# A change to a kernel

A Trainium2 kernel in Tile. Each change is traced through the code before it is run; then its result is given, and at the end why.

## The inputs

From the reference program:

~~~python
D_MODEL = 1024
BATCH = 1
SEQ = 128
DEPTH = 2
DEC_BATCH = 1
DEC_SEQ = 512
PAST_LEN = 128
GRID_W = 64
N_AH_LAYERS = (DEPTH + 1) // 2
N_ML_LAYERS = DEPTH // 2
A_HEADS = 4
A_KV_HEADS = 2
A_GROUP = A_HEADS // A_KV_HEADS
A_HEAD_DIM = 128
A_Q = A_HEADS * A_HEAD_DIM
A_KV = A_KV_HEADS * A_HEAD_DIM
Q_BLOCK = 128
ROPE_THETA = 10000.0
HY_CH = D_MODEL // 2
HY_BANDS = 8
HY_EMB = 1 + 2 * HY_BANDS
HY_W = 64
HY_TARGET = 1e-2
HY_FAST_PCT = 0.3
HY_SLOW_PCT = 1.5
HY_MAX_DECAY = math.log(HY_TARGET) / HY_FAST_PCT
HY_MIN_DECAY = math.log(HY_TARGET) / HY_SLOW_PCT
AH_IN = A_Q + 2 * A_KV + 3 * HY_CH
AH_OUT = A_Q + HY_CH
ML_HEADS = 8
ML_HEAD_DIM = D_MODEL // ML_HEADS
ML_W = ML_HEADS * ML_HEAD_DIM
ML_IN = 4 * ML_W + 4 * ML_HEADS
ML_CHUNK = 64
D_FF = 2816
NORM_EPS = 1e-6
NEG_BIG = -1e30
kernel_name = 'hybrid_diffusion_step'
~~~

The reference program's inputs, by name, type and shape:

~~~text
x_prompt: float32 [1, 128, 1024]
x_sample: float32 [1, 512, 1024]
cache_attn_k: float32 [1, 1, 128, 2, 128]
cache_attn_v: float32 [1, 1, 128, 2, 128]
state_mlstm_C: float32 [1, 1, 2, 8, 128, 128]
state_mlstm_n: float32 [1, 1, 2, 8, 128]
state_mlstm_m: float32 [1, 1, 2, 8]
c: float32 [1, 1024]
c_ctx: float32 [1024]
w_mod: float32 [2, 1024, 6144]
b_mod: float32 [2, 6144]
norm_mix_pre: float32 [2, 1024]
norm_mix_post: float32 [2, 1024]
norm_ffn_pre: float32 [2, 1024]
norm_ffn_post: float32 [2, 1024]
ffn_w_up: float32 [2, 1024, 5632]
ffn_conv_w: float32 [2, 3, 5632]
ffn_conv_b: float32 [2, 5632]
ffn_w_down: float32 [2, 2816, 1024]
ah_w_in: float32 [1, 1024, 2560]
ah_w_out: float32 [1, 1024, 1024]
attn_q_norm: float32 [1, 128]
attn_k_norm: float32 [1, 128]
hy_conv_w: float32 [1, 3, 1536]
hy_conv_b: float32 [1, 1536]
hy_w1: float32 [1, 17, 64]
hy_b1: float32 [1, 64]
hy_w2: float32 [1, 64, 64]
hy_b2: float32 [1, 64]
hy_w3: float32 [1, 64, 1024]
hy_b3: float32 [1, 1024]
hy_sin_freq: float32 [1, 2, 64]
hy_skip: float32 [1, 512]
ml_w_in: float32 [1, 1024, 4128]
ml_b_gates: float32 [1, 32]
ml_conv_w: float32 [1, 3, 2048]
ml_conv_b: float32 [1, 2048]
ml_head_norm: float32 [1, 1024]
ml_w_out: float32 [1, 1024, 1024]
~~~

## The kernel

This version passes the check below. Parts that the changes do not touch are left out, as marked.

~~~python
import math
from contextlib import ExitStack
import numpy as np
import concourse.bass as bass
import concourse.tile as tile
from concourse import mybir
from concourse._compat import with_exitstack
F32 = mybir.dt.float32
FR = mybir.dt.float32r
I32 = mybir.dt.int32
AF = mybir.ActivationFunctionType
ALU = mybir.AluOpType
AX = mybir.AxisListType
P = 128
D = 1024
KT = D // P
LS, LP = 512, 128
T = LS + LP
NTT = T // P
# ... lines 20 to 22 left out
HALVES = ((0, 1, 2), (3, 4))
# ... lines 24 to 27 left out
HC = 512
HE = 17
HW = 64
# ... lines 31 to 35 left out
for _name, _w in (
    ("g_mix0", 8), ("g_ffn0", 8), ("g_mix1", 8), ("g_ffn1", 8),
    ("fw0", 132), ("fb0", 44), ("fw1", 132), ("fb1", 44),
    ("hw", 36), ("hb", 12), ("hskip", 4),
    ("mw", 48), ("mb", 16), ("mnorm", 8), ("gb", 1), ("m0", 1),
    ("c", 16), ("hf0", 1), ("hb1", 1), ("hf1", 1), ("hb2", 1),
    ("idst", 40), ("comb", 2), ("bm0", 48), ("bm1", 48),
):
    VEC[_name] = (_n, _n + _w)
    _n += _w
NV = _n
def bc(ap, shape):
# ... lines 48 to 53 stand in the diff
        self.last = {}
        self.sides = []
        self.ready = set()
        self.cap = {"mm": 3, "aux": 2}
        self.slots = {k: [0.0] * n for k, n in self.cap.items()}
        self.fin = 0.0
        self.cold = 4500.0
        self.after = None
    @property
    def clock(self):
# ... lines 64 to 75 left out
    def avail(self, aps):
        t = 0.0
        for ap in aps:
            nm, bl = self.blocks(ap)
            w = self.wrote.get(nm)
            if w:
                t = max([t] + [w[q] for q in bl if q in w])
        return t
    def issue(self, eng, cost, outs, ins, lat=0.0):
        t = max(self.t[eng], self.avail(ins) + self.LAT)
        for o in outs + [i for i in ins if str(i.space) == bass.MemoryType.PSUM]:
            x = self.last.get(o.name)
            if x is not None and x[1] != eng:
# ... lines 89 to 101 left out
                w[q] = f
        for o in list(outs) + list(ins):
            x = self.last.get(o.name)
            if x is None or x[0] < f:
                self.last[o.name] = (f, eng)
# ... lines 107 to 116 stand in the diff
    def step(self, s):
        keep, self.fin = self.fin, 0.0
        s[2] = ()
        try:
            d = next(s[1])
        except StopIteration:
            self.sides = [x for x in self.sides if x is not s]
            self.fin = keep
            return
        s[0] = max(self.fin, s[0])
        if self.after is not None:
            s[0], self.after = max(self.clock, self.after), None
        if isinstance(d, (list, str)):
            s[2] = d
        elif d is not None:
            s[0] = self.clock + d
        self.fin = keep
    def pump(self):
        while True:
# ... lines 136 to 146 left out
        assert w is not None, [(x[1].__name__, x[2]) for x in self.sides]
        self.step(self.sides[n])
    def until(self, t):
        self.pump()
        while True:
            w, n = self.first()
            if w is None or w >= max(t, self.clock):
                return
            self.step(self.sides[n])
    def need(self, keys):
        for k in keys:
            while k not in self.ready:
                self.advance()
# ... lines 160 to 171 left out
    def gave(self, kind, ap):
        self.slots[kind].append(self.last[ap.name][0])
class Lane:
    def __init__(self, od, engine, key):
        self.od, self.engine, self.key = od, engine, key
# ... lines 177 to 190 left out
    def __getattr__(self, op):
        f = getattr(self.engine, op)
        def call(*args, **kw):
# ... lines 194 to 211 left out
            self.od.issue(self.key, self.cost(op, outs, ins), outs, ins)
            LOG.append((r.ins.name, self.key, self.od.t[self.key]))
# ... lines 214 to 217 left out
class Task:
    def __init__(self, run, src=None, prep=None, hold=False, keys=()):
        self.run, self.src, self.prep, self.hold, self.keys = run, src, prep, hold, keys
        self.w = None
class Bunch:
    def __init__(self, nc, od):
        self.tensor = nc.tensor
        self.vector, self.scalar = Lane(od, nc.vector, "DVE"), Lane(od, nc.scalar, "ACT")
        self.gpsimd, self.sync = Lane(od, nc.gpsimd, "POOL"), Lane(od, nc.sync, "SP")
@with_exitstack
def hybrid_step(ctx: ExitStack, tc: tile.TileContext, A: dict, O: dict):
    od = Order()
    nc = Bunch(tc.nc, od)
# ... lines 231 to 239 stand in the diff
    def const(shape, name, src=None, dt=F32):
        t = cst.tile(shape, dt, tag=name, name=name)
        if src is not None:
            nc.sync.dma_start(t, src)
        return t
    def page(name, dt=F32):
        return pp.tile([P, 648], dt, tag="pg", name=name)
    def row(name, dt=F32):
        return rp.tile([P, D], dt, tag="row", name=name)
    def small(name, n, dt=F32):
        return sp.tile([P, 8], dt, tag="sm", name=name)[:, :n]
    def mm(name):
        t = mmp.tile([P, 1024], F32, tag="mm", name=name)
        od.got("mm", t)
        return t
    def aux(name):
        t = auxp.tile([P, 512], F32, tag="aux", name=name)
        od.got("aux", t)
        return t
    def MM(out, lhsT, rhs, start=True, stop=True):
        r = nc.tensor.matmul(out, lhsT, rhs, start=start, stop=stop)
        n = 1
        for d in rhs.shape[1:]:
            n *= d
        t = max(107.0, n / 2.4 + 2.5)
        t = t if rhs.dtype == FR else max(214.0, 4 * n / 2.4 + 5.0)
        od.issue("PE", t, [out], [lhsT, rhs], 100.0)
        LOG.append((r.ins.name, "PE", od.t["PE"]))
    def TR(out, in_, idn=None):
        r = nc.tensor.transpose(out, in_, ident if idn is None else idn)
        od.issue("PE", 107.0, [out], [in_], 100.0)
        LOG.append((r.ins.name, "PE", od.t["PE"]))
# ... lines 272 to 275 left out
    def V(name, i=0, n=1, p0=0, p1=P):
        o = VEC[name][0]
        return vec[p0:p1, o + i : o + i + n]
    def split(h, l, src):
        nc.scalar.copy(h, src)
        nc.vector.tensor_tensor(l, src, h.bitcast(F32), op=ALU.subtract)
    def rsqrt(ss, n, scale, name, eps=EPS):
        v, y, a = small(name + "v", n), small(name + "y", n), small(name + "a", n)
        nc.vector.tensor_scalar(v, ss, scale, eps, op0=ALU.mult, op1=ALU.add)
        nc.vector.tensor_scalar(a.bitcast(I32), v.bitcast(I32), 1, None, op0=ALU.logical_shift_right)
        nc.vector.tensor_scalar(y.bitcast(I32), a.bitcast(I32), -1, RSQ, op0=ALU.mult, op1=ALU.add)
        for _ in range(3):
# ... lines 288 to 291 left out
    SPLIT3 = ((0, 0), (1, 0), (0, 1))
    def mm3(out, lhs, rhs, first=True, last=True):
# ... lines 294 to 305 left out
    def fm_task(src, act, name, evac, needs=()):
        def run(w):
            od.need(needs)
            od.take("mm")
            ps = mm(name)
            yield from fm_part(ps, w, act, 0)
            yield from fm_part(ps, w, act, 1)
            evac(ps[:, P : P + T])
            od.gave("mm", ps)
        return Task(run, src)
    def fm_head(specs, act, needs_a, needs_b):
        st = [None] * len(specs)
        def early(n):
            def run(w):
                od.need(needs_a)
                od.take("mm")
                st[n] = (mm(specs[n][1]), w)
                yield from fm_part(st[n][0], w, act, 0)
            return Task(run, specs[n][0], hold=True)
        def late(n):
            def run(_):
                od.need(needs_b)
                ps, w = st[n]
                yield from fm_part(ps, w, act, 1)
                specs[n][2](ps[:, P : P + T])
                od.gave("mm", ps)
                release()
            return Task(run)
# ... lines 334 to 358 stand in the diff
        w = lambda t: V(wname, t * nm + m)
        nc.scalar.activation(z[:, 0:T], ps, AF.Identity, bias=V(bname, m), scale=w(1))
        for a, b in ((0, LS), (LS, T)):
            nc.vector.scalar_tensor_tensor(
# ... lines 363 to 366 left out
    cs = const([P, KT, 4], "cs", dt=FR)
    sc = const([P, 16], "sc")
    nc.scalar.activation(sc, V("c", 0, 16), AF.Tanh, scale=0.5)
    nc.vector.scalar_tensor_tensor(sc, sc, 1.0, V("c", 0, 16), op0=ALU.add, op1=ALU.mult)
    nc.vector.tensor_scalar(sc, sc, 0.5, None, op0=ALU.mult)
    split(cs[:, :, 0:4:2], cs[:, :, 1:4:2], sc.rearrange("p (k s) -> p k s", s=2))
    mods = {}
    def mod_shift(l, s, pt, bias):
        m = const([P, KT, 2], f"mod_{l}{s}")
# ... lines 376 to 378 left out
        src = m if bias else pt3
# ... lines 380 to 385 left out
        mods[l, s] = m
        od.ready.add(("mod", l, s))
    def mod_early(l, s):
        st = {}
        def finish():
            r = st["r"]
            yield
            yield "aux"
            pt = aux(f"modt{l}{s}")
            for k in range(KT):
                MM(pt[:, 2 * k : 2 * k + 2], r[0:5, k * P : (k + 1) * P], V("comb", 0, 2, 0, 5))
            mod_shift(l, s, pt, False)
        def make(n, k):
            def run(w):
                if k == 0:
                    od.take("aux")
                    st["acc"] = aux(f"mod{l}{s}{n}")
                acc = st["acc"]
                od.until(od.avail(w))
                for j in range(2):
                    for q in range(2):
                        MM(acc[0:4, :], cs[:, 2 * k + j, :], w[q][:, j * 512 : j * 512 + 512],
                           k == 0 and j == 0 and q == 0, k == 3 and j == 1 and q == 1)
                if k == 3:
                    if n == 0:
                        st["r"] = row(f"modr{l}{s}")
                        nc.sync.dma_start(st["r"][4:5, :], A["b_mod"][l : l + 1, s * D : (s + 1) * D])
                    nc.scalar.copy(st["r"][0:4, n * 512 : n * 512 + 512], acc[0:4, :])
                    od.gave("aux", acc)
                    if n == 1:
                        od.spawn(finish())
                yield
# ... lines 418 to 425 stand in the diff
                yield "aux"
                pt = aux(f"modt{l}{s}")
                for k in range(KT):
                    for g in range(2):
                        MM(pt[:, 2 * k + g : 2 * k + g + 1], acc[g][:, k * P : (k + 1) * P], ones[:, 0:1])
                mod_shift(l, s, pt, True)
                return
            gain = row(f"modn{l}{s}")
            src = A["post_mix" if s == 2 else "post_ffn"][l : l + 1, :]
            nc.sync.dma_start(gain, src.broadcast_to([P, D]))
            for g in range(2):
                t = row(f"gate{l}{s}{g}")
                nc.sync.dma_start(t[0:1, :], A["b_mod"][l : l + 1, s * D : (s + 1) * D])
                for n in range(2):
                    c = slice(n * 512, n * 512 + 512)
                    yield "aux"
                    pb = aux(f"modb{l}{s}{g}{n}")
                    MM(pb, ones, acc[g][:, c], True, False)
                    MM(pb, ones[0:1, :], t[0:1, c], False, True)
                    nc.vector.tensor_tensor(t[:, c], pb, gain[:, c], op=ALU.mult)
# ... lines 446 to 480 stand in the diff
            else:
                nc.scalar.mul(xn[i], xs[i], r[:, j : j + 1])
        yield [("mod", l, s), ("mod", l, s + 1)]
        sh, gs = mods[l, s], mods[l, s + 1]
        for i in tiles:
            g = 0 if i < 4 else 1
            tk = slice(i * P, (i + 1) * P)
            od.side_after(xn[i])
            for b in range(2):
                yield "aux"
                ps = aux(f"{name}t{i}{b}")
                for q in range(4):
                    k = 4 * b + q
                    TR(ps[:, q * P : (q + 1) * P], xn[i][:, k * P : (k + 1) * P])
                y = page(f"{name}y{i}{b}")
                for q in range(4):
                    k = 4 * b + q
                    t = slice(q * P, (q + 1) * P)
                    nc.vector.tensor_scalar(y[:, t], ps[:, t], gs[:, k, g : g + 1], sh[:, k, g : g + 1],
                                            op0=ALU.mult, op1=ALU.add)
                od.gave("aux", ps)
                for q in range(4):
                    k = 4 * b + q
                    split(act[k][0][:, tk], act[k][1][:, tk], y[:, q * P : (q + 1) * P])
                yield 0
            od.ready.add((key, l, i))
    def boundary(pss, tiles, l, s, xs, nxt, name, key):
# ... lines 508 to 534 stand in the diff
    C3 = pi2 - C1 - C2
    PIB = float(np.nextafter(np.float32(np.pi), np.float32(0)))
    def sin_arg(ps, fname, bname, name):
        x = page(name + "x")[:HW, :T]
        k = page(name + "k")[:HW, :T]
        nc.vector.tensor_scalar(x, ps, V(bname, 0, 1, 0, HW), V(fname, 0, 1, 0, HW), op0=ALU.add, op1=ALU.mult)
# ... lines 541 to 546 left out
    def block(b):
        if b == 4:
            return slice(LS, T)
        t0 = (b // 2) + 2 * P * (b % 2)
        return slice(t0, t0 + 2 * P - 1, 2)
    hy = {}
# ... lines 553 to 573 stand in the diff
        src, wt = z[:HE], w[:HE, 0:HW]
        for n, (fn, bn) in enumerate((("hf0", "hb1"), ("hf1", "hb2"))):
            yield "mm"
            ps = mm(f"hyp{n}")
            MM(ps[:HW, 0:512], wt, src[:, 0:512])
            MM(ps[:HW, 512:T], wt, src[:, 512:T])
            x = sin_arg(ps[:HW, 0:T], fn, bn, f"hys{n}")
            od.gave("mm", ps)
            h = page(f"hyh{n}")
            nc.scalar.activation(h[:HW, :T], x, AF.Sin)
            src, wt = h[:HW], w[:HW, HW : 2 * HW]
# ... lines 585 to 587 left out
        c = slice(0, HC)
# ... lines 589 to 609 left out
        for ft in range(2):
            gc, gs = row(f"gc{ft}"), row(f"gs{ft}")
            yield from forward(ft, hs, hd, c, gc, gs, f"g{ft}")
            G.append((gc, gs))
        gp = row("gp")
        yield "mm"
        ps = mm("gpp")
        for q, s_ in enumerate((hs[4], hd[4])):
            MM(ps[:, q * 512 : q * 512 + 512], hy["dfp"][:, q * P : (q + 1) * P], s_[:, c])
        nc.scalar.copy(gp, ps)
        od.gave("mm", ps)
        hy["G"], hy["gp"] = G, gp
        od.ready.add("G")
    vx, vt, yv, mix = {}, {}, {}, {}
    def gated_value(i, z1, zv):
        vx[i] = page(f"vx{i}")
        nc.vector.tensor_tensor(vx[i][:, 0:T], z1[:, 0:T], zv[:, 0:T], op=ALU.mult)
        if not vt:
# ... lines 628 to 640 stand in the diff
        for q in range(2):
            nc.sync.dma_start(hy["dfi"][q], A["idft_s"][q])
        hy["dip"] = page("dip")
        nc.sync.dma_start(hy["dip"][:, 0:256], A["idft_p"])
# ... lines 645 to 677 stand in the diff
            nc.gpsimd.tensor_tensor(tq, vp[:, 512:1024], gp[:, v : v + 512], op=ALU.mult)
            nc.vector.tensor_tensor(yp[n], yp[n], tq, op=op)
        yield
        pend = None
        for hf in range(2):
            cols = slice(hf * 256, hf * 256 + 256)
            ab = [page(f"ab{hf}{q}")[:, 0:512] for q in range(4)]
            for ft in range(2):
                C, S = page(f"vc{ft}{hf}")[:, 0:512], page(f"vs{ft}{hf}")[:, 0:512]
                yield from forward(ft, vt, vt, cols, C, S, f"v{ft}{hf}")
# ... lines 688 to 696 left out
                a, b = slice(0, 256), slice(256, 512)
                o = slice(ft * 256, ft * 256 + 256)
                nc.vector.tensor_tensor(ab[0][:, o], m1[:, a], m1[:, b], op=ALU.add)
                nc.vector.tensor_tensor(ab[2][:, o], m1[:, a], m1[:, b], op=ALU.subtract)
                nc.vector.tensor_tensor(ab[1][:, o], C[:, a], C[:, b], op=ALU.subtract)
                nc.vector.tensor_tensor(ab[3][:, o], C[:, a], C[:, b], op=ALU.add)
                yield
            if hf == 0:
# ... lines 705 to 712 stand in the diff
        nc.gpsimd.tensor_tensor(vx[i][:, 0:T], z[:, 0:T], vx[i][:, 0:T], op=ALU.mult)
        mix[4 + i] = vx[i]
        od.ready.add(("mix", 4 + i))
    at = {}
    def attn_setup():
        at["rope"] = page("rope")[:, 0:512].rearrange("p (i a b) -> p i a b", i=4, a=2)
        nc.sync.dma_start(at["rope"], A["rope"])
        at["qkg"] = row("qkg")[:, 0:768].rearrange("p (a b) -> p a b", a=6)
        nc.sync.dma_start(at["qkg"], A["qk_gain"])
        at["T"] = [page(f"qkT{h}") for h in range(NH + 2)]
        at["kc"] = const([P, 2 * P], "kc", A["cache_kT"])
        at["vv"] = [page(f"vv{i}") for i in range(3)]
        at["v"] = [at["vv"][i // 2][:, (i % 2) * 256 : (i % 2) * 256 + 256] for i in range(6)]
        nc.sync.dma_start(at["v"][5], A["cache_v"])
# ... lines 727 to 732 stand in the diff
        ss = small(f"qss{i}", 6)
        nc.vector.tensor_reduce(ss, n3, axis=AX.X, op=ALU.add)
        r = rsqrt(ss, 6, 1.0 / DH, f"qn{i}")
        nc.vector.tensor_tensor(n3, six(ps[:, 0:768]), bc(r.unsqueeze(2), [P, 6, P]), op=ALU.mult)
        if i == 4:
            nc.sync.dma_start(O["new_v"], at["v"][i])
        od.gave("mm", ps)
        yield
        nc.vector.tensor_tensor(n3, n3, at["qkg"], op=ALU.mult)
        if i == 4:
            nc.sync.dma_start(O["new_k"], sq[:, 512:768])
        else:
            t = six(page(f"qrt{i}")[:, 0:384])
            u = six(page(f"qru{i}")[:, 0:384])
            c = bc(at["rope"][:, i, 0, :].unsqueeze(1), [P, 6, 64])
            s = bc(at["rope"][:, i, 1, :].unsqueeze(1), [P, 6, 64])
# ... lines 749 to 769 left out
    def scores(kv, i, a):
        h, nm = 2 * kv + a, f"{2 * kv + a}{i}"
        tk = slice(i * P, (i + 1) * P)
        nk = 5 if i < 4 else 1
        ps = mm(f"s{nm}")
# ... lines 775 to 788 left out
    def attend():
        units = [(kv, i, a) for kv in range(2) for i in range(NTT) for a in range(2)]
        pth, seen = {}, {}
        def transposed(u, p):
            kv, i, a = u
            nk = 5 if i < 4 else 1
            pt = mm(f"pt{kv}{i}{a}")
            for b in range(nk):
                TR(pt[:, b * P : (b + 1) * P], p[:, b * P : (b + 1) * P])
            pth[u] = page(f"pt{kv}{i}{a}")
            nc.scalar.copy(pth[u][:, 0 : nk * P], pt[:, 0 : nk * P])
            od.gave("mm", pt)
        def values(u):
            kv, i, a = u
            nk = 5 if i < 4 else 1
            h, tk = 2 * kv + a, slice(i * P, (i + 1) * P)
            po = aux(f"po{kv}{i}{a}")
            for b in range(nk):
                v = at["v"][(b if b < 4 else 5) if i < 4 else 4]
                MM(po[:, 0:P], v[:, kv * P : (kv + 1) * P], pth[u][:, b * P : (b + 1) * P], b == 0, b == nk - 1)
            del pth[u]
            if h not in mix:
                mix[h] = page(f"mx{h}")
            nc.scalar.copy(mix[h][:, tk], po[:, 0:P])
            od.gave("aux", po)
# ... lines 814 to 823 stand in the diff
            nc.vector.reciprocal(rr, su)
            nc.vector.tensor_scalar(p, p, rr, None, op0=ALU.mult)
            yield
            yield "mm"
            transposed(u, p)
# ... lines 829 to 836 stand in the diff
        cur = {}
        for half in halves:
            c0, c1 = half[0] * P, half[-1] * P + P
            def prep(k, c0=c0, c1=c1, name=name):
                hh, hl = page(f"{name}h{k}{c0}", FR), page(f"{name}l{k}{c0}", FR)
                split(hh[:, 0 : c1 - c0], hl[:, 0 : c1 - c0], mix[order[k]][:, c0:c1])
                cur[c0, k] = hh, hl
            r += tm_tasks(
                lambda k, i, c0=c0: [x[:, i * P - c0 : i * P - c0 + P] for x in cur[c0, k]],
                lambda k: A[wname][order[k] * P : (order[k] + 1) * P, :], KT, half, f"{name}{half[0]}",
                lambda ps, t: od.spawn(boundary(ps, t, l, 2, xs, nxt(), f"{name}p{t[0]}", "af")),
                prep=prep, needs=lambda k, n=len(half): [key(q) for q in range(KT)] if n == 3 else [key(k)])
        return r
    def act_keys(tag, l, tiles):
        return [(tag, l, i) for i in tiles]
    def up_specs(l, act, hid):
# ... lines 853 to 863 left out
                hid[j] = page(f"hid{l}{j}")
                nc.gpsimd.tensor_tensor(hid[j][:, 0:T], st.pop(j)[:, 0:T], v[:, 0:T], op=ALU.mult)
            return f
        for j in range(NJ):
# ... lines 868 to 891 stand in the diff
                hh, hl = page(f"hh{l}{k}{c0}", FR), page(f"hl{l}{k}{c0}", FR)
                split(hh[:, 0 : c1 - c0], hl[:, 0 : c1 - c0], hid[k][:, c0:c1])
                cur[c0, k] = hh, hl
            ts += tm_tasks(
                lambda k, i, c0=c0: [x[:, i * P - c0 : i * P - c0 + P] for x in cur[c0, k]],
                lambda k: A["w_down"][l, k * P : (k + 1) * P, :], NJ, half, f"dn{l}{half[0]}",
                lambda ps, t: od.spawn(boundary(ps, t, l, 5, xs, nxt and nxt(), f"f{l}p{t[0]}", "am")),
                prep=prep)
        return ts
    class Lazy:
        def __init__(self, name):
            self.name, self.t = name, None
        def __call__(self):
            if self.t is None:
# ... lines 906 to 988 left out
        ps = aux("wsp")
# ... lines 990 to 1019 left out
    def head_mix(h):
# ... lines 1021 to 1024 left out
        ps = mm(f"vT{h}")
# ... lines 1026 to 1033 left out
        ps = mm(f"kT{h}")
# ... lines 1035 to 1045 left out
        ps = mm(f"ST{h}")
# ... lines 1047 to 1054 left out
        for d in range(2):
# ... lines 1056 to 1058 left out
            lhs = bc(sel[:, g : g + 1], [104, P])
# ... lines 1060 to 1131 left out
        ss = small(f"hss{h}", 5)
# ... lines 1133 to 1142 left out
        ps = mm(f"hT{h}")
# ... lines 1144 to 1149 left out
    tasks = []
    act0 = Lazy("a0")
    tasks += mod_early(0, 0) + mod_early(0, 1)
    zz = {}
    def u_spec(m):
        def f(ps):
            z = conv(ps, "hw", "hb", m, 12, f"zh{m}")
            zz[m] = z
            if m >= 8:
                od.spawn(gated_value(m - 8, zz.pop(m - 4), zz.pop(m)))
                if m == 11:
                    od.spawn(hyena_rest())
            elif m < 4:
                od.spawn(hy_out(m, zz.pop(m)))
        return (A["w_u"][m], f"u{m}", f)
    def hyena_rest():
        yield [("vt", i) for i in range(4)]
        yield from long_conv()
    ms = [x for i in range(4) for x in (4 + i, 8 + i)]
    k0, k1 = act_keys("am", 0, HALVES[0]), act_keys("am", 0, HALVES[1])
# ... lines 1170 to 1176 stand in the diff
    def begin_attn(_):
        attn_setup()
        yield
# ... lines 1180 to 1194 stand in the diff
        yield
    tasks.append(Task(consts1))
    hsp = [x for h in range(NMH) for x in head_specs(h)]
    hsp = [(A["w_gate"], "gates", gates)] + hsp
# ... lines 1199 to 1206 stand in the diff
    def fin_n(_):
# ... lines 1208 to 1214 stand in the diff
    def issue(n):
        while state["dma"] < min(n, len(wt_tasks)):
            t = wt_tasks[state["dma"]]
            t.raw = rw.tile([P, 1024], F32, tag="raw", name=f"wr{state['dma']}")
            three = len(t.src.shape) == 3
            nc.sync.dma_start(t.raw.rearrange("p (j c) -> p j c", j=2) if three else t.raw, t.src)
            state["dma"] += 1
    def prefetch():
        n = state["cur"]
        while state["split"] < len(wt_tasks) and state["live"] < BUFS:
            q = state["split"]
            t = wt_tasks[q]
            if q <= n:
                od.need(t.keys)
# ... lines 1229 to 1244 stand in the diff
        state["live"] -= 1
        prefetch()
    state["cur"] = 0
    hy["z"], hy["w"], hy["w3"] = page("hyz"), page("hyw"), row("hyw3")
    nc.sync.dma_start(hy["z"][:HE, :T], A["hy_z"])
    nc.sync.dma_start(hy["w"][:HE, 0:HW], A["hy_w1"])
    nc.sync.dma_start(hy["w"][:HW, HW : 2 * HW], A["hy_w2"])
    nc.sync.dma_start(hy["w3"][: HW + 1, :], A["hy_w3"])
    issue(3)
    hy["dft"] = [row(f"dft{q}") for q in range(2)]
    hy["dfp"] = page("dftp")
    od.spawn(filters())
    def load_filters():
        for q in range(2):
            nc.sync.dma_start(hy["dft"][q], A["dft_s"][q])
        nc.sync.dma_start(hy["dfp"][:, 0:256], A["dft_p"])
        yield
    def prologue_x():
        junk = row("junk")
# ... lines 1264 to 1278 stand in the diff
            release()
    od.drain()
def _consts():
    f64 = np.float64
    out = {"ident": np.eye(P, dtype=np.float32)}
    def parts(n, t, f, sc=1.0):
        a = 2.0 * np.pi * (f[:, None] + 0.5) * t[None, :] / n
        return np.cos(a) * sc, np.sin(a) * sc
# ... lines 1287 to 1290 left out
    for par in range(2):
        c_, s_ = parts(1024, 2 * p + par, f)
        for comp, m in enumerate((c_, s_)):
            for q in range(2):
                s[q, :, par * 2 + comp, :] = m[:, q * P : (q + 1) * P].T
                iv[q, :, par * 2 + comp, :] = m[q * P : (q + 1) * P, :] / 512.0
# ... lines 1297 to 1319 left out
    row = np.repeat(np.arange(LS // 64), 64).astype(np.float32)
# ... lines 1321 to 1335 left out
def _layout(i):
    f = np.float32
    A = _consts()
    A["x"] = np.concatenate([i["x_sample"][0], i["x_prompt"][0]], 0)
    def tiles(w):
# ... lines 1341 to 1409 left out
def kernel(**inputs):
# ... lines 1411 to 1414 left out
    A = {k: nc.dram_tensor(f"in_{k}", a.shape, mybir.dt.from_np(a.dtype), kind="ExternalInput").ap()
# ... lines 1416 to 1430 left out
~~~

## The check

Each version is built for the chip and then run in the instruction-level simulator with its race detector on. The run must end, and the outputs must be finite and agree with the reference within bounds. A version can fail by a data race, a semaphore race, a deadlock, NaN or inf, wrong values, a read of memory that it has not written, or a refusal by the build. The simulator fills memory that was never written with NaN and refuses most reads of bytes that still belong to an earlier tile. Tile gives a tile its slot at its first write; tiles of one tag take their slots in the order in which the code first writes them, while other ready work may be reordered; a deadlock over slots is found when the kernel is built.

## Change 1, to the kernel above

~~~diff
--- before.py
+++ after.py
@@ -48,6 +48,7 @@
     return ap.broadcast_to(list(shape))
 class Order:
     LAT = 125.0
+    SLACK = 1000.0
     def __init__(self):
         self.t = dict.fromkeys(("PE", "DVE", "ACT", "POOL", "SP"), 0.0)
         self.wrote = {}
@@ -107,10 +108,12 @@
         self.fin = max(self.fin, f)
     def side_after(self, *aps):
         self.after = self.avail(aps)
-    def spawn(self, gen, after=()):
-        self.sides.append([max(self.clock, self.avail(after)), gen, ()])
+    def spawn(self, gen, after=(), low=False):
+        self.sides.append([max(self.clock, self.avail(after)), gen, (), low])
     def when(self, s):
         r = s[2]
+        if s[3] and not r:
+            return max(s[0], self.t["DVE"] - self.SLACK, self.t["ACT"] - self.SLACK)
         if isinstance(r, str):
             return max(s[0], min(self.slots[r])) if self.slots[r] else None
         return s[0] if all(k in self.ready for k in r) else None
@@ -231,9 +234,10 @@
     ctx.enter_context(tc.manual_schedule())
     cst = ctx.enter_context(tc.tile_pool(name="cst", bufs=1))
     wp = ctx.enter_context(tc.tile_pool(name="wp", bufs=3))
-    rw = ctx.enter_context(tc.tile_pool(name="rw", bufs=4))
+    rw = ctx.enter_context(tc.tile_pool(name="rw", bufs=3))
+    mw = ctx.enter_context(tc.tile_pool(name="mw", bufs=3))
     rp = ctx.enter_context(tc.tile_pool(name="rp", bufs=11))
-    pp = ctx.enter_context(tc.tile_pool(name="pp", bufs=45))
+    pp = ctx.enter_context(tc.tile_pool(name="pp", bufs=42))
     sp = ctx.enter_context(tc.tile_pool(name="sp", bufs=24))
     mmp = ctx.enter_context(tc.tile_pool(name="mmp", bufs=3, space=bass.MemoryType.PSUM))
     auxp = ctx.enter_context(tc.tile_pool(name="auxp", bufs=2, space=bass.MemoryType.PSUM))
@@ -334,25 +338,37 @@
         return [early(n) for n in range(len(specs))] + [late(n) for n in range(len(specs))]
     def tm_tasks(lhs, src, nk, tiles, name, finish, prep=None, needs=lambda k: (), single=False):
         pss = {}
+        held = {}
+        def step(k, i, w):
+            a = lhs(k, i)
+            od.until(od.avail(list(w) + list(a)))
+            for q, (x, y) in enumerate(SPLIT3):
+                for n in range(2):
+                    s = slice(n * 512, n * 512 + 512)
+                    MM(pss[i][:, s], a[x], w[y][:, s], k == 0 and q == 0, k == nk - 1 and q == 2)
         def make(k):
             def run(w):
                 od.need(needs(k))
+                held[k] = w
+                if k == nk - 2:
+                    yield
+                    return
                 for i in tiles:
                     if k == 0:
                         od.take("mm")
                         pss[i] = mm(f"{name}_{i}")
-                    a = lhs(k, i)
-                    od.until(od.avail(list(w) + list(a)))
-                    for q, (x, y) in enumerate(SPLIT3):
-                        for n in range(2):
-                            s = slice(n * 512, n * 512 + 512)
-                            MM(pss[i][:, s], a[x], w[y][:, s], k == 0 and q == 0, k == nk - 1 and q == 2)
+                    if k == nk - 1:
+                        step(k - 1, i, held[k - 1])
+                        yield
+                    step(k, i, w)
                     if k == nk - 1 and single:
                         finish(pss[i], i)
                     yield
-                if k == nk - 1 and not single:
-                    finish(dict(pss), tiles)
-            return Task(run, src(k), prep=None if prep is None else (lambda: prep(k)), keys=needs(k))
+                if k == nk - 1:
+                    release()
+                    if not single:
+                        finish(dict(pss), tiles)
+            return Task(run, src(k), prep=None if prep is None else (lambda: prep(k)), keys=needs(k), hold=k == nk - 2)
         return [make(k) for k in range(nk)]
     def conv(ps, wname, bname, m, nm, name):
         z = page(name)
@@ -418,8 +434,7 @@
             src = A["w_mod"][l, k * 256 : (k + 1) * 256, s * D + n * 512 : s * D + n * 512 + 512]
             return Task(run, src.rearrange("(j p) c -> p j c", p=P))
         return [make(n, k) for n in range(2) for k in range(4)]
-    def mod_tasks(l, s, keys=()):
-        acc = []
+    def mod_section(l, s):
         def finish():
             yield
             if s not in (2, 5):
@@ -446,35 +461,46 @@
                     od.gave("aux", pb)
                 mods[l, s, g] = t
             od.ready.add(("mod", l, s))
-        def make(k):
-            def go(w):
-                if k == 0:
-                    od.need(keys)
-                    acc.extend(row(f"acc{l}{s}{g}") for g in range(2))
-                    nc.vector.tensor_scalar(acc[0], w, sc[:, 0:1], None, op0=ALU.mult)
-                    nc.scalar.mul(acc[1], w, sc[:, 1:2])
-                else:
-                    c = sc[:, 2 * k : 2 * k + 2]
-                    nc.vector.scalar_tensor_tensor(acc[0], w, c[:, 0:1], acc[0], op0=ALU.mult, op1=ALU.add)
-                    nc.scalar.mul(w, w, c[:, 1:2])
-                    nc.gpsimd.tensor_tensor(acc[1], acc[1], w, op=ALU.add)
-                if k == KT - 1:
-                    od.spawn(finish(), acc)
-            return Task(None, A["w_mod"][l, k * P : (k + 1) * P, s * D : (s + 1) * D], prep=go, keys=keys)
-        return [make(k) for k in range(KT)]
+        def load(k):
+            w = mw.tile([P, D], F32, tag="mw", name=f"mw{l}{s}{k}")
+            nc.sync.dma_start(w, A["w_mod"][l, k * P : (k + 1) * P, s * D : (s + 1) * D])
+            return w
+        w = [load(0), load(1)]
+        acc = [row(f"acc{l}{s}{g}") for g in range(2)]
+        for k in range(KT):
+            if k + 2 < KT:
+                w.append(load(k + 2))
+            od.side_after(w[k])
+            yield
+            c = sc[:, 2 * k : 2 * k + 2]
+            if k == 0:
+                nc.vector.tensor_scalar(acc[0], w[k], c[:, 0:1], None, op0=ALU.mult)
+                nc.scalar.mul(acc[1], w[k], c[:, 1:2])
+            else:
+                nc.vector.scalar_tensor_tensor(acc[0], w[k], c[:, 0:1], acc[0], op0=ALU.mult, op1=ALU.add)
+                nc.scalar.mul(w[k], w[k], c[:, 1:2])
+                nc.gpsimd.tensor_tensor(acc[1], acc[1], w[k], op=ALU.add)
+        od.spawn(finish(), acc)
+    def mod_chain(sections, keys):
+        yield list(keys)
+        for l, s in sections:
+            yield from mod_section(l, s)
+    def spawn_mods(*sections, keys=()):
+        def run(_):
+            od.spawn(mod_chain(sections, keys), low=True)
+            yield
+        return Task(run)
     def new_act(name):
         return [(page(f"{name}h{k}", FR), page(f"{name}l{k}", FR)) for k in range(KT)]
-    def pre_norm(xs, tiles, l, s, act, name, key, junk=None):
+    def pre_norm(xs, tiles, l, s, act, name, key, xn):
         n = len(tiles)
         ss = small(name + "ss", n)
-        xn = {}
         for j, i in enumerate(tiles):
-            xn[i] = row(f"{name}n{i}") if junk is None else junk
             nc.scalar.activation(xn[i], xs[i], AF.Square, accum_out=ss[:, j : j + 1])
-            if junk is not None:
-                xn[i] = xs[i]
         yield
         r = rsqrt(ss, n, 1.0 / D, name)
+        if l == 0 and s == 0:
+            xn = xs
         for j, i in enumerate(tiles):
             if j % 2:
                 nc.vector.tensor_scalar(xn[i], xs[i], r[:, j : j + 1], None, op0=ALU.mult)
@@ -508,27 +534,27 @@
         n = len(tiles)
         ss = small(name + "ss", n)
         t = {}
+        if nxt is not None and tiles[0]:
+            yield [(key, l + (s == 5), i) for i in range(tiles[0])]
+        BF = mybir.dt.bfloat16
+        junk = page(name + "j").bitcast(BF)[:, 0:D]
         for j, i in enumerate(tiles):
             t[i] = row(f"{name}t{i}")
-            nc.scalar.activation(t[i], pss[i], AF.Square, accum_out=ss[:, j : j + 1])
-            if xs[i] is None:
-                xs[i] = row(f"x{i}")
-                nc.sync.dma_start(xs[i], A["x"][i * P : (i + 1) * P, :])
+            nc.scalar.copy(t[i], pss[i])
+            od.gave("mm", pss[i])
+            nc.scalar.activation(junk, t[i], AF.Square, accum_out=ss[:, j : j + 1])
         yield
         r = rsqrt(ss, n, 1.0 / D, name)
         yield [("mod", l, s)]
         for j, i in enumerate(tiles):
-            nc.vector.scalar_tensor_tensor(t[i], pss[i], r[:, j : j + 1], mods[l, s, 0 if i < 4 else 1],
+            nc.vector.scalar_tensor_tensor(t[i], t[i], r[:, j : j + 1], mods[l, s, 0 if i < 4 else 1],
                                            op0=ALU.mult, op1=ALU.mult)
-            od.gave("mm", pss[i])
-        for i in tiles:
             nc.vector.tensor_tensor(xs[i], xs[i], t[i], op=ALU.add)
             if nxt is None:
                 nc.sync.dma_start(O["y"][i * P : (i + 1) * P, :], xs[i])
         if nxt is None:
             return
-        yield
-        yield from pre_norm(xs, tiles, l + (s == 5), 3 if s == 2 else 0, nxt, name + "n", key)
+        yield from pre_norm(xs, tiles, l + (s == 5), 3 if s == 2 else 0, nxt, name + "n", key, t)
     pi2 = 2.0 * math.pi
     C1 = 6.28125
     C2 = float(np.float32(np.float32(pi2 - C1) // 2.0**-22 * 2.0**-22))
@@ -553,21 +579,23 @@
     def forward(ft, src_c, src_s, cols, C, S, name):
         n = cols.stop - cols.start
         for comp, src, dst in ((0, src_c, C), (1, src_s, S)):
-            yield "mm"
-            ps = mm(f"{name}f{comp}")
+            one = n <= 256
+            yield "aux" if one else "mm"
+            ps = (aux if one else mm)(f"{name}f{comp}")
+            w = 256 if one else 512
             for par in range(2):
                 for q in range(2):
                     o = (par * 2 + comp) * 256 + ft * P
-                    MM(ps[:, par * 512 : par * 512 + n], hy["dft"][q][:, o : o + P],
+                    MM(ps[:, par * w : par * w + n], hy["dft"][q][:, o : o + P],
                        src[par * 2 + q][:, cols], q == 0, q == 1)
             t = page(f"{name}o{comp}")[:, 0:n]
-            nc.scalar.copy(t, ps[:, 512 : 512 + n])
+            nc.scalar.copy(t, ps[:, w : w + n])
             nc.vector.tensor_tensor(dst[:, 0:n], ps[:, 0:n], t, op=ALU.add)
             if comp == 0:
                 nc.vector.tensor_tensor(dst[:, n : 2 * n], ps[:, 0:n], t, op=ALU.subtract)
             else:
                 nc.vector.scalar_tensor_tensor(dst[:, n : 2 * n], ps[:, 0:n], -1.0, t, op0=ALU.mult, op1=ALU.add)
-            od.gave("mm", ps)
+            od.gave("aux" if one else "mm", ps)
             yield
     def filters():
         z, w, w3 = hy["z"], hy["w"], hy["w3"]
@@ -628,13 +656,14 @@
             for b in range(5):
                 vt[b] = page(f"vt{b}")
         yield
-        yield "mm"
-        ps = mm(f"vxt{i}")
-        for b in range(5):
-            TR(ps[:, b * P : (b + 1) * P], vx[i][:, block(b)])
-        for b in range(5):
-            nc.scalar.copy(vt[b][:, i * P : (i + 1) * P], ps[:, b * P : (b + 1) * P])
-        od.gave("mm", ps)
+        for bs in ((0, 1, 2, 3), (4,)):
+            yield "aux"
+            ps = aux(f"vxt{i}")
+            for b in bs:
+                TR(ps[:, b % 4 * P : b % 4 * P + P], vx[i][:, block(b)])
+            for b in bs:
+                nc.scalar.copy(vt[b][:, i * P : (i + 1) * P], ps[:, b % 4 * P : b % 4 * P + P])
+            od.gave("aux", ps)
         od.ready.add(("vt", i))
     def load_idft():
         hy["dfi"] = [row(f"dfi{q}") for q in range(2)]
@@ -645,33 +674,37 @@
     def inverse(i, ab, yp):
         ch = slice(i * P, (i + 1) * P)
         cl = (i % 2) * P
-        ps = mm(f"iy{i}")
+        ps = aux(f"iy{i}")
         for par in range(2):
             for n, (ft, comp) in enumerate(((0, 0), (0, 1), (1, 0), (1, 1))):
                 o = (par * 2 + comp) * 256
                 MM(ps[:, par * 256 : par * 256 + 256],
                    ab[par * 2 + comp][:, ft * 256 + cl : ft * 256 + cl + P],
                    hy["dfi"][ft][:, o : o + 256], n == 0, n == 3)
+        ys = vx[i][:, 0:LS].rearrange("p (t a) -> p t a", a=2)
+        nc.vector.scalar_tensor_tensor(ys, ys, V("hskip", i), ps.rearrange("p (a t) -> p t a", a=2),
+                                       op0=ALU.mult, op1=ALU.add)
+        od.gave("aux", ps)
+        yield "aux"
+        ps = aux(f"iz{i}")
         for q in range(2):
-            MM(ps[:, 512:T], yp[q][:, ch], hy["dip"][:, q * P : (q + 1) * P], q == 0, q == 1)
-        ys = vx[i][:, 0:LS].rearrange("p (t a) -> p t a", a=2)
-        nc.vector.scalar_tensor_tensor(ys, ys, V("hskip", i), ps[:, 0:LS].rearrange("p (a t) -> p t a", a=2),
+            MM(ps[:, 0:P], yp[q][:, ch], hy["dip"][:, q * P : (q + 1) * P], q == 0, q == 1)
+        nc.vector.scalar_tensor_tensor(vx[i][:, LS:T], vx[i][:, LS:T], V("hskip", i), ps[:, 0:P],
                                        op0=ALU.mult, op1=ALU.add)
-        nc.vector.scalar_tensor_tensor(vx[i][:, LS:T], vx[i][:, LS:T], V("hskip", i), ps[:, LS:T],
-                                       op0=ALU.mult, op1=ALU.add)
-        od.gave("mm", ps)
+        od.gave("aux", ps)
         od.ready.add(("y", i))
     def long_conv():
         yield ["G"]
         G, gp = hy["G"], hy["gp"]
-        yield "mm"
-        ps = mm("vpp")
+        vp = row("vpc")
         for q in range(2):
-            MM(ps[:, q * 512 : q * 512 + 512], hy["dfp"][:, q * P : (q + 1) * P], vt[4][:, 0:HC])
-        vp = row("vpc")
-        nc.scalar.copy(vp, ps)
-        od.gave("mm", ps)
-        yp = (page("ypr")[:, 0:512], page("ypi")[:, 0:512])
+            yield "aux"
+            ps = aux("vpp")
+            MM(ps, hy["dfp"][:, q * P : (q + 1) * P], vt[4][:, 0:HC])
+            nc.scalar.copy(vp[:, q * 512 : q * 512 + 512], ps)
+            od.gave("aux", ps)
+        ypr = row("yp")
+        yp = (ypr[:, 0:512], ypr[:, 512:1024])
         for n, (u, v, op) in enumerate(((0, 512, ALU.subtract), (512, 0, ALU.add))):
             tq = page(f"vpt{n}")[:, 0:512]
             nc.vector.tensor_tensor(yp[n], vp[:, 0:512], gp[:, u : u + 512], op=ALU.mult)
@@ -705,8 +738,8 @@
                 load_idft()
             yield
             for i in (2 * hf, 2 * hf + 1):
-                yield "mm"
-                inverse(i, ab, yp)
+                yield "aux"
+                yield from inverse(i, ab, yp)
                 yield
     def hy_out(i, z):
         yield [("y", i)]
@@ -727,6 +760,8 @@
     def qkv_evac(ps, i):
         nc.scalar.copy(at["v"][i], ps[:, 768:1024])
         six = lambda x: x.rearrange("p (a b) -> p a b", a=6)
+        if i > 1:
+            yield [("qk", i - 2)]
         sq = row(f"qsq{i}")
         n3 = six(sq[:, 0:768])
         nc.scalar.activation(sq[:, 0:768], ps[:, 0:768], AF.Square)
@@ -814,10 +849,10 @@
             seen[h] = seen.get(h, 0) + 1
             if seen[h] == NTT:
                 od.ready.add(("mix", h))
-        def unit(u):
+        def unit(n, u):
             kv, i, a = u
             nk = 5 if i < 4 else 1
-            yield [("qk", j) for j in (range(NTT - 1) if i < 4 else (4,))]
+            yield [("qk", j) for j in range(NTT)] + [("at", j) for j in range(n - 3)]
             yield "mm"
             p, su, rr = scores(*u)
             yield
@@ -829,8 +864,9 @@
             yield
             yield "aux"
             values(u)
-        for u in units:
-            od.spawn(unit(u))
+            od.ready.add(("at", n))
+        for n, u in enumerate(units):
+            od.spawn(unit(n, u))
     def out_proj(mix, wname, order, l, nxt, xs, halves, name):
         r = []
         key = lambda k: ("mix", l, order[k]) if l else ("mix", order[k])
@@ -868,24 +904,13 @@
             specs.append((A["w_up"][l, j], f"g{l}{j}", gate(j)))
             specs.append((A["w_up"][l, NJ + j], f"u{l}{j}", value(j)))
         return specs
-    def weave(tasks, extra, start):
-        out = list(tasks[:start])
-        rest = tasks[start:]
-        n = 0
-        for q, t in enumerate(rest):
-            out.append(t)
-            while n < len(extra) and n * len(rest) < (q + 1) * len(extra):
-                out.append(extra[n])
-                n += 1
-        return out + extra[n:]
     NPRE = 3
-    def ffn(l, act, nxt, xs, extra):
+    def ffn(l, act, nxt, xs):
         hid, cur = {}, {}
         specs = up_specs(l, act, hid)
         ka, kb = act_keys("af", l, HALVES[0]), act_keys("af", l, HALVES[1])
         ts = fm_head(specs[:NPRE], act, ka, kb)
         ts += [fm_task(s, act, n, f) for s, n, f in specs[NPRE:]]
-        ts = weave(ts, extra, 2 * NPRE)
         for half in HALVES:
             c0, c1 = half[0] * P, half[-1] * P + P
             def prep(k, c0=c0, c1=c1):
@@ -1170,7 +1195,7 @@
     tasks += fm_head([u_spec(m) for m in ms[:NPRE]], act0, k0, k1)
     tasks += [fm_task(*u_spec(m)[:1], act0, *u_spec(m)[1:]) for m in ms[NPRE:]]
     qs = []
-    for half in ((0, 1), (2, 3), (4,)):
+    for half in HALVES:
         qs.append(tm_tasks(lambda k, i: [x[:, i * P : (i + 1) * P] for x in act0[k]],
                            lambda k: A["w_in0"][k * P : (k + 1) * P, 0:D], KT, half, f"qkv{half[0]}",
                            lambda ps, i: od.spawn(qkv_evac(ps, i)), single=True))
@@ -1180,15 +1205,21 @@
     def spawn_attn(_):
         attend()
         yield
-    md = mod_tasks(0, 3) + mod_tasks(0, 4) + mod_tasks(0, 2, [("y", i) for i in range(4)])
     x0 = [fm_task(*u_spec(m)[:1], act0, *u_spec(m)[1:]) for m in range(4)]
-    tasks += [Task(begin_attn)] + qs[0] + qs[1] + qs[2] + [Task(spawn_attn)] + weave(x0, md, 0)
+    tasks += x0 + [Task(begin_attn), spawn_mods((0, 3), (0, 4), (0, 2), keys=[("y", i) for i in range(4)])]
+    tasks += qs[0] + qs[1] + [Task(spawn_attn)]
     xs = [None] * NTT
+    def load_x(_):
+        for i in range(NTT):
+            xs[i] = row(f"x{i}")
+            nc.sync.dma_start(xs[i], A["x"][i * P : (i + 1) * P, :])
+        yield
+    tasks.append(Task(load_x))
     act1 = Lazy("a1")
     tasks += out_proj(mix, "w_out0", [4, 5, 6, 7, 0, 1, 2, 3], 0, act1, xs, HALVES, "o0")
     act2 = Lazy("a2")
-    md = [t for l, s in ((0, 5), (1, 0), (1, 1)) for t in mod_tasks(l, s)]
-    tasks += ffn(0, act1, act2, xs, md)
+    tasks.append(spawn_mods((1, 0), (1, 1), (0, 5), keys=act_keys("af", 0, range(NTT))))
+    tasks += ffn(0, act1, act2, xs)
     def consts1(_):
         ml["msk"] = const([P, 2, P], "msk", A["tmask"])
         ml["n"] = const([P, 16], "ntile")
@@ -1199,8 +1230,7 @@
     ka, kb = act_keys("am", 1, HALVES[0]), act_keys("am", 1, HALVES[1])
     ts = fm_head(hsp[:NPRE], act2, ka, kb)
     ts += [fm_task(s, act2, n, f) for s, n, f in hsp[NPRE:]]
-    md = [t for s in (3, 4, 2) for t in mod_tasks(1, s)]
-    ts = weave(ts, md, 8)
+    ts.insert(8, spawn_mods((1, 3), (1, 4), (1, 2), keys=act_keys("am", 1, range(NTT))))
     tasks += ts
     act3 = Lazy("a3")
     tasks += out_proj(mix1, "w_out1", list(range(8)), 1, act3, xs, ((0, 1), (2,), (3, 4)), "o1")
@@ -1208,7 +1238,8 @@
         nc.sync.dma_start(O["new_n"], ml["n"])
         yield
     tasks.append(Task(fin_n))
-    tasks += ffn(1, act3, None, xs, mod_tasks(1, 5))
+    tasks.append(spawn_mods((1, 5), keys=act_keys("af", 1, range(NTT))))
+    tasks += ffn(1, act3, None, xs)
     wt_tasks = [t for t in tasks if t.src is not None]
     state = {"dma": 0, "split": 0, "live": 0}
     AHEAD, BUFS = 2, 3
@@ -1229,16 +1260,13 @@
             elif not all(k in od.ready for k in t.keys):
                 return
             issue(q + 1)
-            if t.run is None:
-                t.prep(t.raw)
-            else:
-                h = wp.tile([P, 1024], FR, tag="wh", name=f"wh{q}")
-                l = wp.tile([P, 1024], FR, tag="wl", name=f"wl{q}")
-                split(h, l, t.raw)
-                t.w = (h, l)
-                if t.prep is not None:
-                    t.prep()
-                state["live"] += 1
+            h = wp.tile([P, 1024], FR, tag="wh", name=f"wh{q}")
+            l = wp.tile([P, 1024], FR, tag="wl", name=f"wl{q}")
+            split(h, l, t.raw)
+            t.w = (h, l)
+            if t.prep is not None:
+                t.prep()
+            state["live"] += 1
             state["split"] += 1
             issue(state["split"] + 3)
     def release():
@@ -1264,15 +1292,13 @@
         x = [row(f"xa{i}") for i in range(NTT)]
         for i in range(NTT):
             nc.sync.dma_start(x[i], A["x"][i * P : (i + 1) * P, :])
-        od.spawn(pre_norm(x, list(range(NTT)), 0, 0, act0(), "pn0", "am", junk), x)
+        od.spawn(pre_norm(x, list(range(NTT)), 0, 0, act0(), "pn0", "am", [junk] * NTT), x)
     od.spawn(load_filters())
     prologue_x()
     for t in tasks:
         if t.src is not None:
             state["cur"] = wt_tasks.index(t)
         prefetch()
-        if t.run is None:
-            continue
         for _ in t.run(t.w):
             od.pump()
         if t.src is not None and not t.hold:
~~~

### Trace

1. Hunks in order.
- `Order`: `SLACK` and a `low` flag on sides; emission timing only.
- Pools: `rw` 4→3, new `mw` (3), `pp` 45→42.
- `tm_tasks`: task nk-2 is held, and its matmuls are issued inside task nk-1; one extra `release()`.
- `mod_tasks` becomes `mod_section`, `mod_chain`, `spawn_mods`; the weights go through tag `mw` as a side generator.
- `pre_norm`: takes `xn` from the caller.
- `boundary`: new key wait, bf16 `junk` page, PSUM copied early to `t[i]`, `xs` load removed.
- `forward`, `gated_value`, `inverse`, `long_conv`: PSUM moves from `mm` to `aux`; `yp` moves from two pages to one row.
- `qkv_evac`: waits on `("qk", i-2)`. `unit`: waits on all `qk` keys and on earlier `at` keys.
- `weave` removed; qkv uses `HALVES`; `x0` moved before attention; `load_x` added; `t.run is None` paths removed.

2. SBUF per partition. A page is 648×4 = 2592 bytes. `rw` gives up 4096, `mw` adds 3×4096 = 12288, `pp` gives up 3×2592 = 7776. Net +416 bytes. The `cst` total depends on lines left out, so the full sum cannot be formed. The three pool changes balance to within half a KiB. PSUM pools are unchanged: 3×2 + 2×1 = 8 banks.

3. `tm_tasks` with nk=8, tiles (0,1,2). At k=0 three `mm` tiles are taken, equal to the cap of 3, with start at k==0, q==0 once per bank (n=0,1). k=1..5 accumulate. k=6 stores `held[6]` and returns; `hold=True` skips the main loop's release. k=7 runs `step(6,i)` then `step(7,i)`, with stop at q==2 of step 7. Is `wp` (3 slots per tag) exceeded? During k=7, `live` counts 6, 7 and one prefetched task: 3 = `BUFS`. The inner `release()` frees one count after all tiles, and the main loop frees the second. Every reader of weights 6 and 7 is emitted before either release. NJ comes from D_FF 2816/128 = 22, so nk-2 = 20 is never 0. `needs(6)` is still awaited before the return.

4. `rw` at 3. `issue(state["split"] + 3)` runs after `split` is incremented, so the unsplit raws are split..split+2, three tiles. Raw q has had both readers in `split(h, l, t.raw)` emitted. Three slots suffice.

5. `mod_section`. Loads 0 and 1 come first; k=0 loads 2, giving three live `mw` tiles. At k=1, load 3 needs the slot of `w[0]`, whose readers were emitted at k=0. At k=5 load 7 takes the slot of `w[4]`; k=6 and 7 load nothing. `acc[0]` and `acc[1]` are fully written at k=0 before accumulation. `nc.scalar.mul(w[k], w[k], ...)` after the vector read is a tracked write-after-read on a tile. The gpsimd add touches SBUF only. In `when`, a low side with a list wait falls through to the key test, so `yield list(keys)` holds.

6. `boundary`. `page(...)` is [128,648] f32; as bf16 it is 1296 wide, so `[:, 0:D]` fits. It is an SBUF output of ScalarE, never read. `t[i]` is written by `nc.scalar.copy` before the Square and the in-place `scalar_tensor_tensor` read it. `pre_norm` then overwrites `t[i]` as `xn` after the add into `xs[i]` read it. `if l == 0 and s == 0` is true only for the prologue: the boundaries pass (0,3), (1,0), (1,3). `xs` is filled by `load_x`, placed before `out_proj`. The new wait names keys of tiles below `tiles[0]`, which the earlier boundary's `pre_norm` adds under the same `key` and layer.

7. Can that wait close a cycle over `mm`? Boundary (3,4) holds two `mm` tiles until tiles 0..2 are ready. The first boundary has already given its three, and from there uses `aux` and the mod keys. For "o1": (0,1) gives two, (2,) waits holding one, (3,4) waits holding two. The chain (0,1)→(2,)→(3,4) needs no `mm`. The following `fm_head` uses `od.take`, which lies in left-out lines.

8. Mod keys. Chain (0,3),(0,4),(0,2) waits on `y`, which `long_conv` produces through `aux` alone. Chain (1,0),(1,1),(0,5) waits on `af` keys, which need (0,2..4) only. Layer 1 follows the same pattern. No key waits on itself.

9. PSUM flags in shared banks. `forward` with n=256: par 0 writes columns 0:256 (start, stop), then par 1 starts 256:512 in the same bank. The Trainium skill, page "PSUM — Partial Sum Buffer", states that a start clears bits, not data, over the bank; group 0 is complete by then, so its sum stays. Both halves are written before `t` and `dst` read them, and each vector instruction has one PSUM input. In `filters`, n=512 keeps `mm` and w=512. `inverse` closes par 0 at n==3 before par 1 opens; `ps.rearrange` covers all 512 written columns. `iz` writes and reads 0:128. In `gated_value`, b=4 maps to columns 0:128 of a new tile. ScalarE and VectorE reading one bank is serialised by Tile's bank tracking.

10. `aux` holders across a yield. `forward` and `inverse` call `gave` before each yield, so no side holds `aux` while waiting for another.

11. Attention. `qkv_evac` for i=2 holds its `mm` tile until `("qk",0)`. Where `qk` is added and which PSUM tag that part uses lies in left-out lines; evac 0 has given its own tile by then, so one is free. Units wait on `at` j < n-3, an acyclic order with at most four in flight.

12. Row slots, 11. First boundary: `xs` 5, `t` 3, gates (0,2) 2 = 10; the second boundary's `t` rows wait for the first to finish. During `ffn`, section (0,5): `xs` 5, `acc` 2, `gain`, gates 2 = 10. A spawned `finish` can overlap the next section: two more `acc`, 9 with `xs`. With section (0,2) last in its chain, `load_x` follows attention spawn, after `y` has freed `dft`, `G`, `gp`, `vpc`, `yp`, `dfi` only if those sides have finished; that depends on emission timing. During `long_conv`: `dft` 2, `G` 4, `gp`, `vpc`, `yp`, `dfi` 2, `qkg` = 12 names, but `gp` and `vpc` are dead after `yp` is formed, leaving 10 plus `qsq` rows limited by the new `qk` wait. That is 11 or 12 at the peak, the tightest place.

13. Page slots, 42. `act0` 16, `vx` 4, `vt` 5, four `zh` now held until `y`, `dfp`, `dip`, `ab` 4, C, S, `rope`, `qkT` 6, `vv` 3 give 43 by name. `qkT` is first written only after a qkv tile finishes, and `act0` dies with the second half, so the overlap depends on timing not printed.

14. Weighing. No indexing, flag, read-before-write or engine fault appears in the printed lines. The open risks are a slot deadlock in `rp` or `pp` around the qkv phase, and the 416 extra bytes; neither follows for certain. The riskiest new access is two groups in one `aux` bank in `forward`, closed by `q == 0, q == 1` ending par 0 before par 1 starts. The forecast is a pass, with a build-time slot deadlock as the main alternative.

Verdict before the run: it passes the check (chance of passing: 52 in 100).

### Result

The version deadlocked.

~~~text
DeadlockException: Deadlock detected!
Tile gate020_3412 (needed by I-3413, InstDMACopy from kernel.py::197) is waiting for a slot of tag 'row' of pool 'rp' (bufs=11); all of that tag's slots are held by acc020_3112, acc021_3113, modn02_3410, o0p0t0_3175, o0p0t1_3178, o0p0t2_3181, x0_2196, x1_2198, x2_2200, x3_2202, x4_2204.
If the tiles on a line above must be live at the same time, raise bufs= for their tag or give some of them another tag.
  line 1444, in kernel: with tile.TileContext(nc) as tc:
~~~

## Trying a fix

The message says that `gate020` finds all 11 slots of `row` held: `x0_2196` to `x4_2204` (5), `o0p0t0` to `o0p0t2` (3), `acc020`, `acc021` and `modn02`. The change makes `boundary` copy PSUM into `t[i]` and then `yield [("mod", l, s)]`. That key is added only after both gates are written, so the three `t` rows cannot leave first. `finish` needs `acc`, `gain` and the first gate together: 5 + 3 + 2 + 1 + 1 = 12. Step 12 counted gates, but neither `acc` nor `gain`, beside the `t` rows. A repair can supply one row. The new pool `mw` has it: every section with gates ends its chain, its eight weights are read by then, and the next chain waits on keys behind this gate. Raising `rp` would cost 4096 bytes of unknown room. The one line serves all gate sections.

~~~diff
--- before.py
+++ after.py
@@ -446,5 +446,5 @@
                 mod_shift(l, s, pt, True)
                 return
-            gain = row(f"modn{l}{s}")
+            gain = mw.tile([P, D], F32, tag="mw", name=f"modn{l}{s}")
             src = A["post_mix" if s == 2 else "post_ffn"][l : l + 1, :]
             nc.sync.dma_start(gain, src.broadcast_to([P, D]))
~~~

With `gain` in `mw`, `gate020` takes the eleventh row, and `gate021` takes the slot of `acc020`, whose matmuls are issued by then. In `mw` the gain takes the slot of weight 5, already read. No bytes are added. The row count is exactly 11, without slack, so a late section beside other rows, likely in the left-out layer 1 code, could still deadlock, as could the 42 pages. A pass is somewhat more likely than not. Chance of passing: 66 in 100.

The patched version passed the check.

The run confirms that moving `gain` to `mw` cures the fault for the check (the patched version was not run on a chip). The order of `boundary` is kept; what it gives up is the separate row for `gain`, whose load now waits for the last use of an earlier weight in `mw`. At this point `row` has no slack. By the same count, loading `xs` in `boundary`, as before the change, would also free enough rows here; that was not run. The try's remark on left-out layer 1 code was a guess.

## Why change 1 failed

The rule comes from the check and the message: a tile takes its slot at first write, in code order within a tag, and keeps it until its last use. Before the change `boundary` also wrote `t[i]` ahead of its wait for the gates, but it loaded only its own three `xs` rows there. That gave 10 rows with the first gate and at most 11 with both.

On a chip. The build stops while the instructions are being ordered, so no program exists and nothing reaches a chip.

The trace in hindsight. Step 12 visited the right place and miscounted: "First boundary: `xs` 5, `t` 3, gates (0,2) 2 = 10". It assumed that `finish` of (0,2) was complete before the boundary began, and so dropped `acc` and `gain`, which it did count for section (0,5). Nothing printed guarantees that order: (0,2) is last in a `low=True` chain.

Step 8, "No key waits on itself", tested keys only and missed the cycle through slots. Step 13's list sums to 47, not 43.

Step 12 called `long_conv` "the tightest place", and step 14 placed the slot risk "around the qkv phase"; the build stopped at the boundary instead. The patched version keeps the qkv and `long_conv` lines, `pp` at 42 and the extra 416 bytes, so none of them stops the build.

To carry over. When a change moves a producer into a deferred side generator or loads tiles earlier, count the tag's slots for the order in which the consumer writes its tiles first. Include the producer's temporaries and its unwritten output wherever no wait for the producer precedes the consumer's first write.
